# A change to a kernel

A Trainium2 kernel in Tile. Each change is traced through the code before it is run; then its result is given, and at the end why.

## The inputs

From the reference program:

~~~python
D_MODEL = 2048
BATCH = 1
SEQ = 1024
DEPTH = 1
ATTN_HEAD_DIM = 64
ATTN_WIDTH = D_MODEL // 2
ATTN_HEADS = ATTN_WIDTH // ATTN_HEAD_DIM
ATTN_KV_HEADS = ATTN_HEADS // 4
ATTN_GROUP = ATTN_HEADS // ATTN_KV_HEADS
ATTN_KV_COLS = ATTN_KV_HEADS * ATTN_HEAD_DIM
WINDOW = 128
BLOCK = 128
HALO = -(-WINDOW // BLOCK)
N_BUCKETS = 32
MAX_DISTANCE = 128
RET_WIDTH = D_MODEL - ATTN_WIDTH
RET_HEADS = 8
RET_VAL_DIM = RET_WIDTH // RET_HEADS
RET_KEY_DIM = RET_VAL_DIM // 2
RET_QK_COLS = RET_HEADS * RET_KEY_DIM
CHUNK = 128
ROPE_BASE = 10000.0
MIX_WIDTH = ATTN_WIDTH + RET_WIDTH
SPLIT_SIZES = (ATTN_WIDTH, ATTN_KV_COLS, ATTN_KV_COLS, ATTN_WIDTH,
               RET_QK_COLS, RET_QK_COLS, RET_WIDTH, RET_WIDTH)
IN_WIDTH = sum(SPLIT_SIZES)
EPS = 1e-6
kernel_name = 'hymba_swa_retention_block'
_drawn_inputs = setup_inputs
def setup_inputs(seed: int = 0) -> dict:
    key = jax.random.key(seed)
    ks = jax.random.split(key, 12)
    f32 = jnp.float32
    x = jax.random.normal(ks[0], (BATCH, SEQ, D_MODEL), f32)
    norm_w = 1.0 + 0.02 * jax.random.normal(ks[1], (DEPTH, D_MODEL), f32)
    w_in = jax.random.normal(ks[2], (DEPTH, D_MODEL, IN_WIDTH), f32) * D_MODEL ** -0.5
    attn_sink = 0.5 * jax.random.normal(ks[3], (DEPTH, ATTN_HEADS), f32)
    rel_bias = 0.1 * jax.random.normal(ks[4], (N_BUCKETS, ATTN_HEADS), f32)
    attn_out_norm_w = 1.0 + 0.02 * jax.random.normal(ks[5], (DEPTH, ATTN_WIDTH), f32)
    scales = jnp.log(2.0 ** (5.0 + jnp.arange(RET_HEADS, dtype=f32)) - 1.0)
    ret_decay_fwd = scales[None] + 0.05 * jax.random.normal(ks[6], (DEPTH, RET_HEADS), f32)
    ret_decay_bwd = scales[None] + 0.05 * jax.random.normal(ks[7], (DEPTH, RET_HEADS), f32)
    ret_gn_w = 1.0 + 0.02 * jax.random.normal(ks[8], (DEPTH, RET_WIDTH), f32)
    w_out = jax.random.normal(ks[9], (DEPTH, MIX_WIDTH, D_MODEL), f32) * MIX_WIDTH ** -0.5
    final_norm_w = 1.0 + 0.02 * jax.random.normal(ks[10], (D_MODEL,), f32)
    return {'x': x, 'norm_w': norm_w, 'w_in': w_in, 'attn_sink': attn_sink,
            'rel_bias': rel_bias, 'attn_out_norm_w': attn_out_norm_w,
            'ret_decay_fwd': ret_decay_fwd, 'ret_decay_bwd': ret_decay_bwd,
            'ret_gn_w': ret_gn_w, 'w_out': w_out, 'final_norm_w': final_norm_w}
def setup_inputs(seed=0):
    import zlib
    import numpy as np
    out = dict(_drawn_inputs(seed))
    spreads = {}
    factors = {'attn_sink': 8.0, 'attn_out_norm_w': 7.398, 'ret_gn_w': 8.0, 'final_norm_w': 2.863}
    for name, (base, spread) in spreads.items():
        noise = np.random.default_rng([zlib.crc32(name.encode()), seed]).standard_normal(out[name].shape)
        drawn = base * np.exp(spread * noise) if base else spread * noise
        out[name] = __import__('jax').numpy.asarray(drawn.astype(out[name].dtype))
    for name, factor in factors.items():
        out[name] = (out[name] * factor).astype(out[name].dtype)
    return out
~~~

## The kernel

This version passes the check below. Parts that the changes do not touch are left out, as marked.

~~~python
from collections import deque
from contextlib import ExitStack
import concourse.bass as bass
import concourse.tile as tile
from concourse import mybir
from concourse._compat import with_exitstack
from concourse.masks import make_identity
F32 = mybir.dt.float32
F32R = mybir.dt.float32r
AF = mybir.ActivationFunctionType
ALU = mybir.AluOpType
PSUM = bass.MemoryType.PSUM
DRAM = bass.MemoryType.DRAM
S, D, E = 1024, 2048, 5632
NK = D // 128
NT = S // 128
EPS = 1e-6
ATT, RET = 0, 1024
NT2 = 6
# ... lines 20 to 29 stand in the diff
    V, A, G, T, SP = nc.vector, nc.scalar, nc.gpsimd, nc.tensor, nc.sync
    dram = ctx.enter_context(tc.tile_pool(name="dram", bufs=1, space=DRAM))
    gd = dram.tile([2048, S], F32, name="gd")
    md = dram.tile([2048, S], F32, name="md")
    mpd = dram.tile([8, 128, 2, S], F32, name="mpd")
    kd = dram.tile([256, S], F32, name="kd")
    vd = dram.tile([4, 128, 8, 64], F32, name="vd")
    br = dram.tile([16, 512], F32, name="br")
    bd = dram.tile([16, 128, 512], F32, name="bd")
    dd = dram.tile([8, 128, 128], F32, name="dd")
# ... lines 40 to 47 stand in the diff
    hp = ctx.enter_context(tc.tile_pool(name="h", bufs=1))
    wp = ctx.enter_context(tc.tile_pool(name="w", bufs=1))
    com = ctx.enter_context(tc.tile_pool(name="com", bufs=1))
# ... lines 51 to 57 stand in the diff
    nsink = cp.tile([128, 16], F32, name="nsink")
    sink = cp.tile([128, 16], F32, name="sink")
    kdec = cp.tile([128, 16], F32, name="kdec")
    cdec = cp.tile([128, 16], F32, name="cdec")
# ... lines 62 to 65 left out
    phase = [stp]
    def nm(p):
        cnt[0] += 1
        return f"{p}{cnt[0]}"
    pend, given, serial = deque(), {}, {}
    def out_of(pool, shape, dt, tag, bufs):
        n = given[tag] = given.get(tag, -1) + 1
        last = max((k for k, x in enumerate(pend) if x[2][0] == tag and x[2][1] <= n - bufs), default=-1)
        for _ in range(last + 1):
            pend.popleft()[1]()
        t = pool.tile(shape, dt, tag=tag, name=nm(tag + "_"), bufs=bufs)
        serial[t.name] = (tag, n)
        return t
    def store(dst, src, t, then=None, delay=7):
        def go():
            SP.dma_start(dst, src)
            if then is not None:
                then()
        pend.append((pt[0] + delay, go, serial[t.name]))
    def flush(everything=False):
        while pend and (everything or pend[0][0] <= pt[0]):
            pend.popleft()[1]()
    def t2(dt=F32):
        return out_of(com, [128, 512], dt, "t2", NT2)
    def et_(tag):
# ... lines 91 to 102 stand in the diff
        return ps.tile([128, 512], F32, tag=tag, name=nm("ps" + tag), bufs=bufs)
    def pS():
        return psum("ST", 3)
    def pT():
        return psum("ST", 3)
    def pO():
        return psum("O", 1)
    def pM():
        return [psum("Ma", 2), psum("Ma", 2), psum("Mb", 2), psum("Mb", 2)]
    def tt(eng, o, x, y, op):
        eng.tensor_tensor(o, x, y, op)
    def stt(eng, o, x, s, y, op0, op1):
        eng.scalar_tensor_tensor(o, x, s, y, op0, op1)
    def split(o_hi, o_lo, x, eng=None):
        A.copy(o_hi, x)
        tt(eng or V, o_lo, x, o_hi.bitcast(F32), ALU.subtract)
    def rsqrt_small(v, k, tag, bufs=1):
        y = small(k, tag + "y", bufs)
        t = small(k, tag + "t", bufs)
        tt(G, y, v, mhalf[:, :k], ALU.pow)
        newton(t, v, y)
        return y, t
# ... lines 125 to 128 left out
    def col_to_rows(col, dst):
        for h in range(2):
            p = pS()
            for i in range(4):
                c = 4 * h + i
                T.matmul(
                    p[:, 128 * i : 128 * i + 128],
                    col[:, c : c + 1].to_broadcast([128, 128]),
                    ident,
                    start=(i == 0),
                    stop=True,
                    skip_group_check=True,
# ... lines 141 to 163 stand in the diff
        while queue and n > 0:
            g, wait = queue[0]
            if wait is not None:
                if callable(wait):
                    if not wait():
                        return
                elif step[0] < wait:
                    return
            try:
                r = next(g)
            except StopIteration:
                queue.popleft()
# ... lines 176 to 182 stand in the diff
        if pt[0] >= due[0]:
# ... lines 184 to 189 stand in the diff
    def drain(queue, until):
        while until not in done:
            if not queue:
                flush(True)
                if until is None or until in done:
                    return
            g, _ = queue[0]
            try:
                queue[0] = (g, next(g))
            except StopIteration:
                queue.popleft()
    xraw, xrest = {}, {}
    def t4():
        return out_of(stp, [128, 1024], F32, "t4", 5)
    def x_load(k):
        if k < NK:
            xraw[k] = t4()
            if k:
                SP.dma_start(xraw[k], a["xT"][k])
            else:
                for z in range(2):
# ... lines 211 to 217 stand in the diff
        if k < NK:
            r = xraw.pop(k)
            n = nw[:, k : k + 1]
            if k >= 14:
                for z in range(2):
                    for part in range(2):
                        xrest[k, part, z] = rt(F32R)
            for z in (0, 512) if k == 0 or k >= 14 else (0,):
                z1 = z + 512 if k == 0 or k >= 14 else 1024
                hi, lo, x = hx(k, 0, z, z1), hx(k, 1, z, z1), r[:, z:z1]
# ... lines 228 to 232 left out
    rb = []
# ... lines 234 to 237 left out
        SP.dma_start(sink, bass.AP(tensor=sb.tensor, offset=sb.offset, ap=[[0, 128], [1, 16]]))
# ... lines 239 to 266 left out
        tiles = {}
# ... lines 268 to 280 left out
        s2 = ssq.rearrange("p (t h) -> p t h", h=2)
# ... lines 282 to 285 left out
        for _ in range(7):
# ... lines 287 to 290 left out
        apace[0] = 2.7
        yield
    def decay():
# ... lines 294 to 306 left out
        u, z, z2, acc, lg = (small(24, n) for n in ("lu", "lz", "lz2", "lacc", "lg"))
# ... lines 308 to 342 left out
        for p in range(4):
            t = t2()
            o = t[:, 0:256]
            A.activation(o[:, 0:128], ab[:, 256:384], AF.Exp, scale=lg[:, 16 + p : 17 + p])
            A.activation(o[:, 128:256], ab[:, 384:512], AF.Exp, scale=lg[:, 20 + p : 21 + p])
# ... lines 348 to 390 stand in the diff
        for b, t in enumerate(tiles):
            et, hf = b // 2, b % 2
            stt(V, t, t, 0.125, rb[hf], ALU.mult, ALU.mult)
            store(kd[128 * et : 128 * et + 128, 512 * hf : 512 * hf + 512], t, t)
            yield
    def q_post(i, tiles):
        for b, t in enumerate(tiles):
            et, hf = b // 2, b % 2
            for part in range(2):
                x = t2(F32R)
                if part == 0:
                    A.copy(x, t)
                    hi = x
                else:
                    tt(V, x, t, hi.bitcast(F32), ALU.subtract)
                last = (lambda: done.add(("qa", i))) if b == 3 and part else None
                store(qsd[2 * i + et, part, :, 512 * hf : 512 * hf + 512], x.bitcast(F32), x, last)
            yield
    def rope_post(i, tiles):
        for b, t in enumerate(tiles):
            et, hf = b // 2, b % 2
# ... lines 412 to 429 stand in the diff
        att = phase[0]
        def k4(dt):
            return att.tile([128, 1024], dt, tag="k4", name=nm("k4_"), bufs=3)
        kh, kl, vs = k4(F32R), k4(F32R), k4(F32R)
        bias, qj, P, PT, st = {}, {}, {}, {}, {}
        def load_bias(h):
            bias[h] = att.tile([128, 384], F32, tag="bias", name=nm("bias"), bufs=3)
# ... lines 437 to 453 left out
        for hf in range(2):
# ... lines 455 to 532 left out
    def attn_sum(g):
        for kk in (2 * g, 2 * g + 1):
            for hf in range(2):
                sl = slice(512 * hf, 512 * hf + 512)
                x, y = t2(), t2()
                for part, z in ((0, x), (1, y)):
# ... lines 539 to 544 stand in the diff
                if kk:
                    A.activation(y, x, AF.Square)
                    tt(G, acc[0][:, sl], acc[0][:, sl], y, ALU.add)
                else:
# ... lines 549 to 554 stand in the diff
            T.matmul(
                p[:, 2 * t : 2 * t + 2], acc[0][:, 128 * t : 128 * t + 128], ones,
                start=(t == 0), stop=True, skip_group_check=True,
            )
        V.tensor_scalar(v, p[:, 0:16].rearrange("p (t z) -> p t z", z=2)[:, :, 0], 1.0 / 1024, EPS, ALU.mult, ALU.add)
        y, t = rsqrt_small(v, 8, "an")
        tt(V, y, y, t, ALU.mult)
        for _ in range(5):
# ... lines 563 to 568 left out
    def ret_job(p):
# ... lines 570 to 711 left out
            (),
            ((o_tr, 1, 1),),
        ):
# ... lines 715 to 754 stand in the diff
        if count[kind, i] == 4:
            done.add((kind, i))
    def evac(u, b, p, st):
        kind, i = STD[u]
        hf = b % 2
        d = t2()
        if kind in ("va", "vr"):
# ... lines 762 to 773 left out
            if kind == "vr":
                dst = vrd[i, :, 2 * b : 2 * b + 2, :]
                store(dst, d.rearrange("p (c e) -> p c e", c=2), d, lambda: one_more("vr", i))
        elif kind == "ka":
            (V.tensor_copy if b % 2 else A.copy)(d, p)
        else:
# ... lines 780 to 790 stand in the diff
    x_load(1)
    w_load(1)
    x_load(2)
    x_load(3)
    G.memset(ones, 1.0)
    A.copy(ones[:, 0:1], ones[:, 1:2])
    w_split(0)
    x_split(0)
    x_split(1)
# ... lines 800 to 809 stand in the diff
    def attention(g):
        yield ready(("qa", g), ("bias", g), "att")
        yield from attn_job(g)
# ... lines 813 to 818 stand in the diff
    for u, (kind, i) in enumerate(STD):
        if u == 2:
            drain(aux, "rows")
        banks = [pS(), pS(), pT(), pO()] if u in (2, 4) else pM()
        st = []
        last_u = u == NS - 1
        for pos in range(NK):
# ... lines 826 to 834 left out
            if u == U_ATT and pos == 0:
                drain(aux, "decay")
                flush(True)
                ph_ctx.close()
                phase[0] = ph_ctx.enter_context(tc.tile_pool(name="att", bufs=1, reuse_waits="tile"))
                acc[0] = phase[0].tile([128, 1024], F32, tag="acc", name="acc")
                done.add("att")
                for g in range(1, 4):
                    aux.append((bias_copies(g), None))
# ... lines 844 to 849 stand in the diff
                        c_split(r)
                for r in range(2 * pos - 4, 2 * pos - 2):
                    c_load(0, r)
            wh, wl = wsp[wi]
            first, last = pos == 0, pos == NK - 1
            for b in range(4):
                p = banks[b]
# ... lines 857 to 872 left out
                if last:
                    if u >= 1:
                        drain(aux, "rb")
                    evac(u, b, p, st)
                point()
            if kk == 1:
                del wsp[wi]
        if kind == "ka":
            post.append((k_post(st), None))
        elif kind == "qa":
# ... lines 883 to 1176 stand in the diff
    first = np.array([12, 16, 23, 32, 46, 64, 91])
    large = 8 + np.searchsorted(first, n, side="right")
    bucket = np.where(n < 8, n, large) + np.where(np.arange(512) > 255, 16, 0)
# ... lines 1180 to 1203 left out
def _layout(i):
# ... lines 1205 to 1208 left out
    qa, ka, va, ga, qr, kr, vr, gr = 0, 1024, 1280, 1536, 2560, 3072, 3584, 4608
    def columns(kind, n):
        if kind == "qk":
            return np.concatenate([w[:, qr + 128 * n : qr + 128 * n + 128], w[:, kr + 128 * n : kr + 128 * n + 128]], axis=1)
        c0 = {"qa": qa, "ka": ka, "va": va, "ga": ga, "vr": vr, "gr": gr}[kind] + 256 * n
        c = w[:, c0 : c0 + 256]
        return c[:, paired(256)] if kind == "ga" else c
# ... lines 1216 to 1234 stand in the diff
        "attn_sink": np.asarray(i["attn_sink"]),
        "rel_bias": np.asarray(i["rel_bias"]),
        "ret_decay_fwd": np.asarray(i["ret_decay_fwd"]),
        "ret_decay_bwd": np.asarray(i["ret_decay_bwd"]),
        "final_norm_w": np.asarray(i["final_norm_w"]),
# ... lines 1240 to 1257 left out
~~~

## The check

Each version is built for the chip and then run in the instruction-level simulator with its race detector on. The run must end, and the outputs must be finite and agree with the reference within bounds. A version can fail by a data race, a semaphore race, a deadlock, NaN or inf, wrong values, a read of memory that it has not written, or a refusal by the build. The simulator fills memory that was never written with NaN and refuses most reads of bytes that still belong to an earlier tile. Tile gives a tile its slot at its first write; tiles of one tag take their slots in the order in which the code first writes them, while other ready work may be reordered; a deadlock over slots is found when the kernel is built. The race detector takes semaphore waits and drains, with what follows from them, as order. Queue order serves between TensorE's matmuls and transposes, except in the row-tile case below; on another engine it does not order a compute instruction's write after an earlier compute instruction's read, whatever the distance. It also counts as data races, when nothing orders them, two engines on one PSUM bank and 32-partition quadrant, reads included; two matmuls from different row tiles of one tiling mode into one bank and quadrant; and two Pool instructions in which different Q7 cores both read or both write the same 16 partitions, the cores being counted from each operand's start partition. A wait on an engine's compute instruction covers its earlier compute instructions. Most reads of SBUF or PSUM bytes last written under another tensor's name are refused, padding included.

## Change 1, to the kernel above

~~~diff
--- before.py
+++ after.py
@@ -20,10 +20,17 @@
 STD = [("ka", 0), ("va", 0), ("qa", 0), ("qa", 1), ("qa", 2), ("qa", 3)]
 for _p in range(4):
     STD += [("qk", _p), ("vr", _p)]
-FAST = [("ga", _p) for _p in range(4)] + [("gr", _p) for _p in range(4)]
-U_ATT = 5
-NS, NF = len(STD), len(FAST)
+STD += [("ga", _p) for _p in range(4)] + [("gr", _p) for _p in range(4)]
+U_ATT, U_RET = 5, 15
+NS = len(STD)
 W_STD = 8 * NS
+W_OUT = [
+    (f, u, p, j)
+    for f in range(2)
+    for u in range(2)
+    for p in ((0, 1, 2, 3, 6, 4, 5) if f and u else (0, 1, 2, 3, 4, 6, 5))
+    for j in range(4)
+]
 @with_exitstack
 def hybrid_block(ctx: ExitStack, tc: tile.TileContext, a: dict, out: bass.AP):
     nc = tc.nc
@@ -40,8 +47,9 @@
     qdd = dram.tile([4, 128, 2, 128], F32, name="qdd")
     rbd = dram.tile([128, S], F32, name="rbd")
     qsd = dram.tile([8, 2, 128, S], F32, name="qsd")
-    cd = dram.tile([2, 28, 128, 512], F32, name="cd")
-    yd = dram.tile([NF, 4, 128, 512], F32, name="yd")
+    cd = dram.tile([2, 4, 4, 128, 512], F32, name="cd")
+    wd = dram.tile([2, 2, 4, 4, 128, 512], F32, name="wd")
+    yd = dram.tile([2, 16, 128, 512], F32, name="yd")
     rqk = dram.tile([4, 2, 128, S], F32, name="rqk")
     vrd = dram.tile([4, 128, 8, 256], F32, name="vrd")
     cp = ctx.enter_context(tc.tile_pool(name="const", bufs=1))
@@ -51,7 +59,9 @@
     ps = ctx.enter_context(tc.tile_pool(name="ps", bufs=1, space=PSUM))
     ph_ctx = ctx.enter_context(ExitStack())
     stp = ph_ctx.enter_context(tc.tile_pool(name="start", bufs=1))
-    hT = hp.tile([128, 28, 1024], F32R, name="hT")
+    def h4(n, dt=F32R):
+        return hp.tile([128, 4, 1024], dt, tag=f"h{n}", name=f"h{n}{'r' if dt == F32R else 'f'}", bufs=1)
+    H = [h4(n) for n in range(7)]
     ident = cp.tile([128, 128], F32, name="ident")
     nw = cp.tile([128, NK], F32, name="nw")
     ew = cp.tile([128, 16], F32, name="ew")
@@ -91,12 +101,12 @@
         return out_of(com, [128, 512], F32, tag, 2 if tag == "e12" else 1)
     def rt(dt):
         return wp.tile([128, 512], dt, tag="r", name=nm("r"), bufs=8)
+    wide = [None]
     def wpair(i):
-        return w_high(), w_low()
-    def w_high():
-        return wp.tile([128, 512], F32R, tag="wh", name=nm("wh"), bufs=3)
-    def w_low():
-        return wp.tile([128, 512], F32R, tag="wl", name=nm("wl"), bufs=4)
+        pool = wp if wide[0] is None or i % 2 else wide[0]
+        return tuple(pool.tile([128, 512], F32R, tag=t, name=nm(t), bufs=2) for t in ("wh", "wl"))
+    def wc_():
+        return out_of(com, [128, 512], F32, "wc", 3)
     def small(k, tag, bufs=1):
         return phase[0].tile([128, k], F32, tag=tag, name=nm(tag), bufs=bufs)
     def psum(tag, bufs):
@@ -141,23 +151,52 @@
                 )
             A.copy(dst[h], p)
     wraw, wsp = {}, {}
-    n_w = [W_STD]
+    n_w = W_STD + len(W_OUT)
     def w_src(i):
-        if i >= W_STD:
-            return a["w_out"][(i - W_STD) % 64]
-        u, j = divmod(i, 8)
-        return a["w_in"][8 * u + (j + 7) % 8 if u == NS - 1 else i]
+        if i < W_STD:
+            u, j = divmod(i, 8)
+            return a["w_in"][8 * u + (j + 7) % 8 if u == NS - 1 else i]
+        f, u, p, j = W_OUT[i - W_STD]
+        return wd[f, u, p - 2, j] if 2 <= p <= 5 else quarter(f, u, j, {0: 0, 1: 2, 6: 3}[p])
+    def quarter(f, u, j, q):
+        return a["w_out"][16 * (2 * u + q % 2) + 8 * f + j + 4 * (q // 2)]
     def w_load(i):
-        if i < n_w[0] and i not in wraw and i not in wsp:
+        if i < n_w and i not in wraw and i not in wsp:
             r = et_(("e11", "e21")[i % 2] if i < W_STD else ("e11", "e22", "e21", "e12")[i % 4])
             SP.dma_start(r, w_src(i))
             wraw[i] = r
     def w_split(i):
-        if i < n_w[0] and i not in wsp:
+        if i < n_w and i not in wsp:
             hi, lo = wpair(i)
-            split(hi, lo, wraw.pop(i), G if i < W_STD else V)
+            split(hi, lo, wraw.pop(i), V if i >= W_STD and W_OUT[i - W_STD][0] else G)
             wsp[i] = (hi, lo)
-    jobs, aux, post = deque(), deque(), deque()
+    def w_combine(f):
+        for u in range(2):
+            for j in range(4):
+                x, y = wc_(), wc_()
+                SP.dma_start(x, quarter(f, u, j, 1))
+                SP.dma_start(y, quarter(f, u, j, 0))
+                yield
+                yield
+                tt(V, y, x, y, ALU.subtract)
+                store(wd[f, u, 1, j], y, y)
+                z = wc_()
+                SP.dma_start(z, quarter(f, u, j, 3))
+                yield
+                yield
+                tt(V, x, z, x, ALU.subtract)
+                store(wd[f, u, 2, j], x, x)
+                tt(V, z, z, y, ALU.subtract)
+                store(wd[f, u, 0, j], z, z)
+                yield
+                v = wc_()
+                SP.dma_start(v, quarter(f, u, j, 2))
+                yield
+                yield
+                tt(V, v, v, z, ALU.subtract)
+                store(wd[f, u, 3, j], v, v)
+                yield
+    jobs, aux, post, slow = deque(), deque(), deque(), deque()
     step = [0]
     done = set()
     def pump(queue, n):
@@ -176,7 +215,7 @@
                 continue
             queue[0] = (g, r)
             n -= 1
-    pt, due, pace, adue, apace = [0], [0], [3.1], [0], [2.0]
+    pt, due, pace, adue, apace = [0], [0], [3.2], [0], [2.0]
     def point():
         pt[0] += 1
         flush()
@@ -184,6 +223,8 @@
             due[0] = max(due[0], pt[0] - 1) + pace[0]
             pump(jobs, 1)
         pump(post, 1)
+        if pt[0] % 5 == 0:
+            pump(slow, 1)
         if pt[0] >= adue[0]:
             adue[0] = max(adue[0], pt[0] - 1) + apace[0]
             pump(aux, 1)
@@ -211,7 +252,7 @@
                     SP.dma_start(xraw[k][:, 512 * z : 512 * z + 512], a["xT"][k][:, 512 * z : 512 * z + 512])
     def hx(k, part, c0, c1):
         if k < 14:
-            return hT[:, 2 * k + part, c0:c1]
+            return H[k // 2][:, 2 * (k % 2) + part, c0:c1]
         z = c0 // 512
         return xrest[k, part, z][:, c0 - 512 * z : c1 - 512 * z]
     def x_split(k):
@@ -348,43 +389,6 @@
             store(qdd[p], o.rearrange("p (d i) -> p d i", d=2), t, (lambda: done.add("decay")) if p == 3 else None)
             if p % 2:
                 yield
-    def combine(ph):
-        loaded = {}
-        def load(j):
-            loaded[j] = [t4() for _ in range(2)]
-            for y in range(2):
-                SP.dma_start(loaded[j][y], a["xT"][8 * ph + 4 * y + j])
-        load(0)
-        yield
-        load(1)
-        yield
-        for j in range(4):
-            b = []
-            for y in range(2):
-                k = 8 * ph + 4 * y + j
-                for z in range(2):
-                    b.append(loaded[j][y][:, 512 * z : 512 * z + 512])
-                    stt(V, b[-1], b[-1], nw[:, k : k + 1], rb[z], ALU.mult, ALU.mult)
-                yield
-            b11, b12, b21, b22 = b
-            for p, x, y in ((0, b11, 0), (6, b22, 1), (1, b21, 1)):
-                store(cd[ph, 4 * p + j], x, loaded[j][y])
-            def less(p, x, y):
-                c = out_of(stp, [128, 512], F32, "crow", 8)
-                tt(V, c, x, y, ALU.subtract)
-                last = (lambda: done.add(("built", ph))) if (j, p) == (3, 5) else None
-                store(cd[ph, 4 * p + j], c, c, last)
-                return c
-            c1 = less(3, b12, b11)
-            yield
-            c2 = less(2, b22, c1)
-            yield
-            less(4, b22, b12)
-            yield
-            less(5, b21, c2)
-            if j + 2 < 4:
-                load(j + 2)
-            yield
     def k_post(tiles):
         while "rb" not in done:
             yield
@@ -412,18 +416,27 @@
             sl = slice(512 * hf, 512 * hf + 512)
             cs = et_("e22")
             SP.dma_start(cs, a["cos"][:, sl])
-            for _ in range(4):
+            for _ in range(3):
                 yield
             sh = t2()
             V.stream_shuffle(sh, t, [z ^ 1 for z in range(32)])
             tt(G, t, t, cs, ALU.mult)
+            for _ in range(4):
+                yield
             sn = et_("e22")
             SP.dma_start(sn, a["sin"][:, sl])
-            for _ in range(5):
+            for _ in range(6):
                 yield
             tt(V, sh, sh, sn, ALU.mult)
             tt(V, t, t, sh, ALU.add)
             store(rqk[i, et, :, sl], t, t, lambda: one_more("qk", i))
+            yield
+    def g_post(kind, i, tiles):
+        for b, t in enumerate(tiles):
+            et, hf = b // 2, b % 2
+            A.activation(t, t, AF.Silu)
+            c = (0 if kind == "ga" else 8) + 2 * i + et
+            store(gd[128 * c : 128 * c + 128, 512 * hf : 512 * hf + 512], t, t, lambda: one_more(kind, i))
             yield
     acc = [None]
     def attn_job(g):
@@ -539,6 +552,7 @@
                     SP.dma_start(z, mpd[kk, 64 * part : 64 * part + 64, :, sl].rearrange("d h t -> (d h) t"))
                 yield
                 yield
+                yield
                 tt(V, x, x, y, ALU.add)
                 last = (lambda: done.add(("sum", g))) if kk % 2 and hf else None
                 store(md[128 * kk : 128 * kk + 128, sl], x, x, last)
@@ -549,6 +563,8 @@
                     A.activation(acc[0][:, sl], x, AF.Square)
                 yield
     def attn_norm():
+        for _ in range(5):
+            yield
         v = small(8, "anv")
         p = pS()
         for t in range(8):
@@ -715,40 +731,49 @@
             for f, *args in todo:
                 f(*args)
             yield
-    omix = {}
-    def orow(r, part):
-        return hT[:, r, 512 * part : 512 * part + 512] if r < 28 else omix[r][part]
-    mixing = deque()
     def premix(kk):
         for hf in range(2):
             sl = slice(512 * hf, 512 * hf + 512)
-            r, g, n = t2(), t2(), t2()
+            r, g = t2(), t2()
             SP.dma_start(r, md[128 * kk : 128 * kk + 128, sl])
             SP.dma_start(g, gd[128 * kk : 128 * kk + 128, sl])
-            SP.dma_start(n, rbd[:, sl])
-            yield
-            yield
-            tt(G, g, g, n, ALU.mult)
+            if kk < 8:
+                n = t2()
+                SP.dma_start(n, rbd[:, sl])
+                yield
+                yield
+                tt(G, g, g, n, ALU.mult)
             yield
             yield
             stt(V, r, r, ew[:, kk : kk + 1], g, ALU.mult, ALU.mult)
-            store(md[128 * kk : 128 * kk + 128, sl], r, r, (lambda: done.add(("pre", kk))) if hf else None)
-    def mixed_load(kk, hf):
-        r, g = t2(), None
-        sl = slice(512 * hf, 512 * hf + 512)
-        SP.dma_start(r, md[128 * kk : 128 * kk + 128, sl])
-        if kk >= 8:
-            g = t2()
-            SP.dma_start(g, gd[128 * kk : 128 * kk + 128, sl])
-        mixing.append((kk, hf, r, g))
-    def mixed_row():
-        kk, hf, r, g = mixing.popleft()
-        if g is not None:
-            stt(V, r, r, ew[:, kk : kk + 1], g, ALU.mult, ALU.mult)
-        row = 16 * hf + kk
-        if row >= 28:
-            omix[row] = (rt(F32R), rt(F32R))
-        split(orow(row, 0), orow(row, 1), r)
+            store(md[128 * kk : 128 * kk + 128, sl], r, r, (lambda: done.add(("pre", kk))) if hf else None, 2)
+    def q_mix(f, j, q):
+        kk = 8 * f + j + 4 * (q % 2)
+        return md[128 * kk : 128 * kk + 128, 512 * (q // 2) : 512 * (q // 2) + 512]
+    def combine(f, j):
+        yield ready(("pre", 8 * f + j), ("pre", 8 * f + 4 + j))
+        q = [t2() for _ in range(4)]
+        for n in (0, 2, 3, 1):
+            SP.dma_start(q[n], q_mix(f, j, n))
+        yield
+        yield
+        yield
+        c = t2()
+        tt(V, c, q[0], q[2], ALU.subtract)
+        store(cd[f, 2, j], c, c, None, 2)
+        tt(V, q[2], q[2], q[3], ALU.add)
+        store(cd[f, 1, j], q[2], q[2], None, 2)
+        yield
+        tt(V, q[0], q[2], q[0], ALU.subtract)
+        store(cd[f, 0, j], q[0], q[0], None, 2)
+        tt(V, q[1], q[1], q[0], ALU.subtract)
+        store(cd[f, 3, j], q[1], q[1], lambda: done.add(("comb", f, j)), 2)
+        yield
+    def row_src(f, r):
+        p, j = divmod(r, 4)
+        if p in (2, 3, 4, 6):
+            return cd[f, {2: 0, 3: 1, 4: 2, 6: 3}[p], j]
+        return q_mix(f, j, {0: 0, 1: 1, 5: 3}[p])
     count = {}
     def one_more(kind, i):
         count[kind, i] = count.get((kind, i), 0) + 1
@@ -780,11 +805,11 @@
             tt(V, d, p, rb[hf], ALU.mult)
         st.append(d)
     staged = {}
-    def c_load(ph, r):
+    def c_load(f, r):
         staged[r] = t2()
-        SP.dma_start(staged[r], cd[ph, r])
+        SP.dma_start(staged[r], row_src(f, r))
     def c_split(r):
-        split(hT[:, r, 0:512], hT[:, r, 512:1024], staged.pop(r))
+        split(H[r // 4][:, r % 4, 0:512], H[r // 4][:, r % 4, 512:1024], staged.pop(r))
     SP.dma_start(nw, a["nw"])
     w_load(0)
     x_load(0)
@@ -800,10 +825,10 @@
     aux.append((setup(), 2))
     aux.append((sumsq(), 9))
     aux.append((bias_rows(), None))
-    aux.append((combine(0), None))
     aux.append((bias_copies(0), None))
-    aux.append((combine(1), None))
     aux.append((decay(), None))
+    slow.append((w_combine(0), 16))
+    slow.append((w_combine(1), None))
     att_open = [False]
     def ready(*names):
         return lambda: all(n in done for n in names)
@@ -813,6 +838,9 @@
     def after(gen, *names):
         yield ready(*names)
         yield from gen
+    def retention(p):
+        yield ready(("qk", p), ("vr", p), "ret")
+        yield from ret_job(p)
     for g in range(4):
         jobs.append((attention(g), None))
     jobs.append((after(attn_norm(), ("sum", 3)), None))
@@ -844,6 +872,23 @@
                 for g in range(4):
                     aux.append((after(attn_sum(g), ("attn", g)), None))
                 apace[0] = 3.0
+            if u == U_RET and pos == 0:
+                drain(jobs, ("attn", 3))
+                drain(aux, ("sum", 3))
+                drain(jobs, "attn_norm")
+                flush(True)
+                ph_ctx.close()
+                phase[0] = ph_ctx.enter_context(tc.tile_pool(name="ret", bufs=1, reuse_waits="tile"))
+                done.add("ret")
+                pace[0], apace[0] = 3.8, 2.4
+                for g in range(4):
+                    jobs.append((retention(g), None))
+                for c in range(8):
+                    aux.append((after(premix(c), ("ga", c // 2)), None))
+                for j in range(4):
+                    aux.append((combine(0, j), None))
+            if last_u and pos == 2:
+                drain(aux, ("comb", 0, 3))
             if last_u and pos >= 2:
                 for r in range(2 * pos - 6, 2 * pos - 4):
                     if r >= 0:
@@ -883,294 +928,187 @@
             post.append((q_post(i, st), None))
         elif kind == "qk":
             post.append((rope_post(i, st), None))
-    raws, sums, ready_w, banks, outs = {}, {}, {}, {}, {}
-    def raw_load(q, names):
-        if q < 2 * NF:
-            for x in names:
-                raws[q, x] = rt(F32)
-                SP.dma_start(raws[q, x], a["w_fast"][q, x])
-    loads = {}
-    for q in range(2 * NF):
-        loads[q, 2], loads[q, 4] = [(q + 1, (0, 1))], [(q + 1, (2, 3))]
-    def prep_sums(q, p):
-        eng = V if q >= NF else G
-        if p == 2:
-            s1, s2 = rt(F32), rt(F32)
-            sums[q] = (s1, s2)
-            tt(eng, s1, raws[q, 2], raws[q, 3], ALU.add)
-            tt(eng, s2, s1, raws[q, 0], ALU.subtract)
-        elif p == 4:
-            w2 = raws[q, 2]
-            tt(eng, w2, raws[q, 0], w2, ALU.subtract)
-    def prep(q, p):
-        src = {0: raws[q, 0], 1: raws[q, 1], 4: raws.get((q, 2)), 5: raws.get((q, 3))}.get(p)
-        if src is None:
-            src = sums[q][0 if p == 3 else 1]
-        hi, lo = wpair(q)
-        split(hi, lo, src, G)
-        ready_w[q, p] = (hi, lo)
-        if p == 2:
-            tt(V if q >= NF else G, src, raws[q, 1], src, ALU.subtract)
-        for at, names in loads.get((q, p), ()):
-            raw_load(at, names)
-    def multiply(q, p):
-        if p in (0, 1, 3):
-            banks[q, "abc"[(0, 1, 3).index(p)]] = psum("Ma" if p == 0 else "Mb", 2)
-        bank = banks[q, {0: "a", 2: "a", 4: "a", 5: "a", 1: "b", 3: "c", 6: "c"}[p]]
-        wh, wl = ready_w.pop((q, p))
-        for j in range(4):
-            ws = slice(128 * j, 128 * j + 128)
-            hh, hl = hT[:, 4 * p + j, 0:512], hT[:, 4 * p + j, 512:1024]
-            T.matmul(bank, wh[:, ws], hh, start=(j == 0 and p in (0, 1, 3)), stop=False, skip_group_check=True)
-            T.matmul(bank, wh[:, ws], hl, start=False, stop=False, skip_group_check=True)
-            T.matmul(bank, wl[:, ws], hh, start=False, stop=(j == 3), skip_group_check=True)
-            point()
-    def partial(q, b):
-        if (q, b) not in outs:
-            outs[q, b] = et_(("e11", "e12", "e21", "e22")[b])
-            if q >= NF:
-                SP.dma_start(outs[q, b], yd[q - NF, b])
-        return outs[q, b]
-    def collect(q, p):
-        x, ph = q % NF, q // NF
-        ba, bb, bc = (banks.get((q, c)) for c in "abc")
-        def take(b, bank):
-            o = partial(q, b)
-            if ph:
-                tt(V, o, bank, o, ALU.add)
-            else:
-                A.copy(o, bank)
-            return o
-        if p == 0:
-            take(0, ba)
-        elif p == 1:
-            tt(V, outs[q, 0], bb, outs[q, 0], ALU.add)
-            deliver(q, 0)
-        elif p == 2:
-            take(1, ba)
-        elif p == 4:
-            o = take(3, ba)
-            tt(V, o, bc, o, ALU.add)
-            deliver(q, 3)
-        elif p == 5:
-            take(2, ba)
-            deliver(q, 2)
-        elif p == 6:
-            tt(V, outs[q, 1], bc, outs[q, 1], ALU.add)
-            deliver(q, 1)
-    def deliver(q, b):
-        t = outs.pop((q, b))
-        if q < NF:
-            store(yd[q, b], t, t)
-            return
-        kind, i = FAST[q - NF]
-        et, hf = b // 2, b % 2
-        sl = slice(512 * hf, 512 * hf + 512)
-        def finished():
-            one_more(kind, i)
-        A.activation(t, t, AF.Silu)
-        c = (0 if kind == "ga" else 8) + 2 * i + et
-        store(gd[128 * c : 128 * c + 128, sl], t, t, finished)
-    slots = []
-    for q in range(2 * NF + 2):
-        for qq, p in ((q, 0), (q - 1, 4), (q, 1), (q - 1, 6), (q, 2), (q - 1, 5), (q, 3)):
-            if 0 <= qq < 2 * NF:
-                slots.append((qq, p))
-    LAST = 2 * NF - 1
-    def retention(p):
-        yield ready(("qk", p), ("vr", p), "ret")
-        yield from ret_job(p)
-    raw_load(0, (0, 1, 2, 3))
-    prep(*slots[0])
+        elif kind in ("ga", "gr"):
+            post.append((g_post(kind, i, st), None))
     for r in range(26, 28):
         c_split(r)
-    prep_sums(*slots[2])
-    prep(*slots[1])
+    drain(jobs, ("ret", 3))
+    drain(slow, None)
+    drain(post, None)
+    flush(True)
+    ph_ctx.close()
+    outp = phase[0] = wide[0] = ph_ctx.enter_context(tc.tile_pool(name="outp", bufs=1, reuse_waits="tile"))
+    fw = outp.tile([128, D], F32, name="fw")
+    s_ = a["final_norm_w"]
+    SP.dma_start(fw, bass.AP(tensor=s_.tensor, offset=s_.offset, ap=[[0, 128], [1, D]]))
+    E = {}
+    squares, yrows = {}, {}
+    def y_block(u, e, t):
+        tok, c0 = 512 * (e // 2) + 128 * t, 1024 * u + 512 * (e % 2)
+        return slice(tok, tok + 128), slice(c0, c0 + 512)
+    def e_load(f, u, e):
+        if f and u and e >= 2:
+            yrows[e] = h4(e - 2, F32)
+        for t in range(4):
+            if f and u and e < 2:
+                d = rt(F32)
+            elif f and u:
+                d = yrows[e][:, t, 0:512]
+            elif f and e == 2 and t:
+                d = wc_()
+            else:
+                d = out_of(outp, [128, 512], F32, "acc", 13)
+            rows, cols = y_block(u, e, t)
+            SP.dma_start(d, yd[u, 4 * e + t] if f else a["x"][rows, cols])
+            E[f, u, e, t] = d
+    def e_done(f, u, e, t):
+        d = E[f, u, e, t]
+        if not f:
+            store(yd[u, 4 * e + t], d, d)
+            return
+        tt8 = 4 * (e // 2) + t
+        if tt8 not in squares:
+            squares[tt8] = small(4, "yq", 8)
+        c = 2 * u + e % 2
+        x = t2()
+        A.activation(x, d, AF.Square, accum_out=squares[tt8][:, c : c + 1])
+        if not u or e == 3:
+            _, cols = y_block(u, e, t)
+            weigh.append((d, cols))
+    weigh = deque()
+    def finish(e2, t):
+        v = small(1, "fv", 2)
+        V.tensor_reduce(v, squares[4 * e2 + t], mybir.AxisListType.X, ALU.add)
+        V.tensor_scalar(v, v, 1.0 / D, EPS, ALU.mult, ALU.add)
+        y, w = rsqrt_small(v, 1, "f", 2)
+        tt(V, y, y, w, ALU.mult)
+        for u, e in ((0, 2 * e2), (0, 2 * e2 + 1), (1, 2 * e2), (1, 2 * e2 + 1)):
+            d = E[1, u, e, t]
+            rows, cols = y_block(u, e, t)
+            if not u or e == 3:
+                A.activation(d, d, AF.Copy, scale=y)
+            else:
+                stt(V, d, d, y, fw[:, cols], ALU.mult, ALU.mult)
+            SP.dma_start(out[rows, cols], d)
+    def finish_last(p):
+        e, t = 2, 3
+        d = E[1, 1, e, t]
+        rows, cols = y_block(1, e, t)
+        v0, v = small(1, "fv0"), small(1, "fv", 2)
+        q4 = squares[7]
+        tt(V, v0, q4[:, 0:1], q4[:, 1:2], ALU.add)
+        tt(V, v0, v0, q4[:, 3:4], ALU.add)
+        V.tensor_scalar(v0, v0, 1.0 / D, EPS, ALU.mult, ALU.add)
+        h = small(2, "fh")
+        x = t2()
+        for z in range(2):
+            c = slice(256 * z, 256 * z + 256)
+            tt(V, d[:, c], p[:, c], d[:, c], ALU.add)
+            A.activation(x[:, c], d[:, c], AF.Square, accum_out=h[:, z : z + 1])
+        stt(V, v, h[:, 0:1], 1.0 / D, v0, ALU.mult, ALU.add)
+        stt(V, v, h[:, 1:2], 1.0 / D, v, ALU.mult, ALU.add)
+        y, w = rsqrt_small(v, 1, "f", 2)
+        tt(V, d, d, fw[:, cols], ALU.mult)
+        tt(V, y, y, w, ALU.mult)
+        for n, (u, e) in enumerate(((0, 2), (1, 3), (0, 3), (1, 2))):
+            d = E[1, u, e, 3]
+            rows, cols = y_block(u, e, 3)
+            if n % 2 == 0:
+                A.activation(d, d, AF.Copy, scale=y)
+            else:
+                V.tensor_scalar(d, d, y, None, ALU.mult)
+            SP.dma_start(out[rows, cols], d)
+    for j in range(4):
+        for kk in (8 + j, 12 + j):
+            aux.append((premix(kk), None))
+        if j:
+            aux.append((combine(1, j - 1), None))
+    aux.append((combine(1, 3), None))
+    apace[0] = 1.3
     step[0] = 16 * NS
-    old, coming, mix_next = deque(), deque(), [0]
-    for n, (q, p) in enumerate(slots):
-        if n + 2 < len(slots):
-            prep(*slots[n + 2])
-        if n + 3 < len(slots):
-            prep_sums(*slots[n + 3])
-        if n + 1 < len(slots):
-            q1, p1 = slots[n + 1]
-            if q1 >= NF and p1 in (0, 2, 4, 5):
-                partial(q1, {0: 0, 2: 1, 4: 3, 5: 2}[p1])
-        multiply(q, p)
-        collect(q, p)
-        for _ in range(2):
-            if old and old[0][0] <= n:
-                c_split(old.popleft()[1])
-            if coming:
-                r = coming.popleft()
+    coming = deque()
+    xset = None
+    into = {0: (0,), 1: (0,), 2: (1,), 3: (3,), 4: (3,), 5: (2,), 6: (1,)}
+    e_load(0, 0, 0)
+    nprod = len(W_OUT) // 4
+    for n in range(nprod):
+        f, u, p, _ = W_OUT[4 * n]
+        final = f == 1 and u == 1
+        if p == 0:
+            sets = ([psum("Ma", 2), psum("Ma", 2), psum("Mb", 2), psum("Mb", 2)], [pS(), pS(), pT(), pO()])
+            X, Y = sets if (2 * f + u) % 2 == 0 else sets[::-1]
+        banks = Y if p in (1, 3, 6) else X
+        if p == 0:
+            e_load(f, u, 1)
+        elif p == 2:
+            e_load(f, u, 3)
+        elif p == 3:
+            e_load(f, u, 2)
+        elif p == 6 and (f, u) != (1, 1):
+            e_load(*((f, 1) if not u else (1, 0)), 0)
+        if (f, u, p) == (0, 1, 0):
+            drain(aux, ("comb", 1, 3))
+            flush(True)
+        def done_with(t):
+            e = into[p][0]
+            if final and p == 5 and t == 3:
+                finish_last(banks[t])
+                return
+            d = E[f, u, e, t]
+            tt(V, d, banks[t], d, ALU.add)
+            if p in (1, 5) or (p == 4) or (p == 6):
+                e_done(f, u, e, t)
+            if final and p == 5:
+                finish(1, t)
+        def products(j, t):
+            wh, wl = wsp[W_STD + 4 * n + j]
+            hh, hl = (H[p][:, j, 512 * z + 128 * t : 512 * z + 128 * t + 128] for z in range(2))
+            fresh = j == 0 and p in (0, 1, 3)
+            T.matmul(banks[t], hh, wh, start=fresh, stop=False, skip_group_check=True)
+            T.matmul(banks[t], hh, wl, start=False, stop=False, skip_group_check=True)
+            T.matmul(banks[t], hl, wh, start=False, stop=(j == 3), skip_group_check=True)
+        def stream(i):
+            w_split(i + 1)
+            w_load(i + 2)
+            w_load(i + 3)
+        if final and p == 5:
+            for j in range(4):
+                stream(W_STD + 4 * n + j)
+            while weigh:
+                d, cols = weigh.popleft()
+                tt(V, d, d, fw[:, cols], ALU.mult)
+            for t in range(4):
+                for j in range(4):
+                    products(j, t)
+                    point()
+                done_with(t)
+        else:
+            for j in range(4):
+                stream(W_STD + 4 * n + j)
+                for t in range(4):
+                    products(j, t)
+                    if j == 3:
+                        done_with(t)
+                    point()
+                if coming and (f, u) == (0, 1):
+                    c_split(coming.popleft())
+                if weigh:
+                    d, cols = weigh.popleft()
+                    tt(V, d, d, fw[:, cols], ALU.mult)
+        for j in range(4):
+            wsp.pop(W_STD + 4 * n + j)
+        if (f, u) == (0, 1):
+            while coming:
+                c_split(coming.popleft())
+            for r in range(4 * p, 4 * p + 4):
                 c_load(1, r)
-                old.append((n + 1, r))
-        if q == NF - 1:
-            coming.extend(4 * p + j for j in range(4))
-        if (q, p) == (1, 2):
-            drain(jobs, ("attn", 3))
-            drain(aux, ("sum", 3))
-            drain(jobs, "attn_norm")
-            flush(True)
-            ph_ctx.close()
-            phase[0] = ph_ctx.enter_context(tc.tile_pool(name="ret", bufs=1, reuse_waits="tile"))
-            done.add("ret")
-            pace[0], apace[0] = 3.3, 2.0
-            for g in range(4):
-                jobs.append((retention(g), None))
-            for kk in range(8):
-                aux.append((after(premix(kk), ("ga", kk // 2)), None))
-        if n >= slots.index((LAST, 0)):
-            stage = n - slots.index((LAST, 0))
-            if stage == 0:
-                drain(aux, ("pre", 7))
-            for _ in range(2):
-                kk = mix_next[0]
-                if kk >= 14 or (kk >= 12 and ("gr", 2) not in done):
-                    break
-                mix_next[0] += 1
-                if kk >= 8:
-                    drain(jobs, ("ret", (kk - 8) // 2))
-                mixed_load(kk, 0)
-                if len(mixing) > 1:
-                    mixed_row()
-        if (q, p) == (LAST, 6):
-            n_w[0] = W_STD + 112
-            w_load(W_STD)
-            w_load(W_STD + 1)
-            w_split(W_STD)
-    assert mix_next[0] == 14, mix_next
-    while mixing:
-        mixed_row()
-    base = 16 * NS
-    outp = None
-    half1 = deque(range(16))
-    for hf in range(2):
-        ys = []
-        for cb in range(4):
-            un = 4 * hf + cb
-            if un == 7:
-                break
-            banks4 = pM() if un % 2 == 0 else [pS(), pS(), pT(), pO()]
-            for k in range(NK):
-                s = 16 * un + k
-                step[0] = base + s
-                wi = W_STD + s
-                w_split(wi + 1)
-                w_load(wi + 2)
-                w_load(wi + 3)
-                if un == 0 and k == 9:
-                    drain(jobs, ("ret", 3))
-                    mixed_load(14, 0)
-                    mixed_load(15, 0)
-                if un == 0 and k == 11:
-                    mixed_row()
-                    mixed_row()
-                if un == 0 and k == 14:
-                    ph_ctx.close()
-                    outp = phase[0] = ph_ctx.enter_context(tc.tile_pool(name="outp", bufs=1, reuse_waits="tile"))
-                    fw = outp.tile([128, D], F32, name="fw")
-                    s_ = a["final_norm_w"]
-                    SP.dma_start(fw, bass.AP(tensor=s_.tensor, offset=s_.offset, ap=[[0, 128], [1, D]]))
-                wh, wl = wsp.pop(wi)
-                mhs, mls = orow(16 * hf + k, 0), orow(16 * hf + k, 1)
-                for b in range(4):
-                    p = banks4[b]
-                    mh, ml = mhs[:, 128 * b : 128 * b + 128], mls[:, 128 * b : 128 * b + 128]
-                    T.matmul(p, mh, wh, start=(k == 0), stop=False)
-                    T.matmul(p, mh, wl, start=False, stop=False)
-                    T.matmul(p, ml, wh, start=False, stop=(k == NK - 1))
-                    if k == NK - 1:
-                        evac_out(nc, a, outp, ys, hf, cb, b, p, nm, t2)
-                    point()
-                if un and hf == 0 and (half1 or mixing) and k % 2:
-                    if half1:
-                        mixed_load(half1.popleft(), 1)
-                    if len(mixing) > 1 or not half1:
-                        mixed_row()
-                if un >= 4 and un <= 6:
-                    i0 = 16 * (un - 4) + k
-                    if i0 % 3 == 0 and i0 // 3 < 16:
-                        kk = i0 // 3
-                        r = t2()
-                        SP.dma_start(r, a["w_out"][48 + kk])
-                        split(hT[:, kk, 0:512], hT[:, kk, 512:1024], r, G)
-        if hf == 0:
-            aux.append((finish_out(nc, ys, [0, 1, 2, 3], fw, out, hf, rsqrt_small, small), None))
-        else:
-            for b in range(4):
-                p = psum("Ma" if b < 2 else "Mb", 2)
-                for k in range(NK):
-                    mh = orow(16 + k, 0)[:, 128 * b : 128 * b + 128]
-                    ml = orow(16 + k, 1)[:, 128 * b : 128 * b + 128]
-                    wh, wl = hT[:, k, 0:512], hT[:, k, 512:1024]
-                    T.matmul(p, mh, wh, start=(k == 0), stop=False)
-                    T.matmul(p, mh, wl, start=False, stop=False)
-                    T.matmul(p, ml, wh, start=False, stop=(k == NK - 1))
-                if b < 3:
-                    evac_out(nc, a, outp, ys, hf, 3, b, p, nm, t2)
-                    for _ in finish_out(nc, ys, [b], fw, out, hf, rsqrt_small, small):
-                        pass
-                else:
-                    finish_last(nc, a, outp, ys[b], p, fw, out, rsqrt_small, small, nm, t2)
-def evac_out(nc, a, outp, ys, hf, cb, b, p, nm, t2):
-    if cb == 0:
-        y = outp.tile([128, D], F32, tag="y", name=nm("y"), bufs=4)
-        q = outp.tile([128, 4], F32, tag="yq", name=nm("yq"), bufs=8)
-        ys.append((y, q))
-    y, q = ys[b]
-    r = t2()
-    tok = 512 * hf + 128 * b
-    sl = slice(512 * cb, 512 * cb + 512)
-    nc.sync.dma_start(r, a["x"][tok : tok + 128, sl])
-    nc.vector.tensor_tensor(y[:, sl], p, r, ALU.add)
-    nc.scalar.activation(r, y[:, sl], AF.Square, accum_out=q[:, cb : cb + 1])
-def finish_out(nc, ys, which, fw, out, hf, rsqrt_small, small):
-    V = nc.vector
-    for b in which:
-        y, q = ys[b]
-        v = small(1, "fv")
-        V.tensor_reduce(v, q, mybir.AxisListType.X, ALU.add)
-        V.tensor_scalar(v, v, 1.0 / D, EPS, ALU.mult, ALU.add)
-        r, t = rsqrt_small(v, 1, "f")
-        V.tensor_tensor(r, r, t, ALU.mult)
-        tok = 512 * hf + 128 * b
-        for cb in range(4):
-            sl = slice(512 * cb, 512 * cb + 512)
-            V.scalar_tensor_tensor(y[:, sl], y[:, sl], r, fw[:, sl], ALU.mult, ALU.mult)
-            nc.sync.dma_start(out[tok : tok + 128, sl], y[:, sl])
-            yield
-def finish_last(nc, a, outp, yq, p, fw, out, rsqrt_small, small, nm, t2):
-    V, A = nc.vector, nc.scalar
-    y, q = yq
-    tok = S - 128
-    r = t2()
-    nc.sync.dma_start(r, a["x"][tok : tok + 128, 1536:2048])
-    v0, v = small(1, "fv0"), small(1, "fv")
-    V.tensor_reduce(v0, q[:, 0:3], mybir.AxisListType.X, ALU.add)
-    V.tensor_scalar(v0, v0, 1.0 / D, EPS, ALU.mult, ALU.add)
-    for cb in range(3):
-        sl = slice(512 * cb, 512 * cb + 512)
-        V.tensor_tensor(y[:, sl], y[:, sl], fw[:, sl], ALU.mult)
-    h = small(2, "fh")
-    for z in range(2):
-        sl, c = slice(1536 + 256 * z, 1792 + 256 * z), slice(256 * z, 256 * z + 256)
-        V.tensor_tensor(y[:, sl], p[:, c], r[:, c], ALU.add)
-        nc.scalar.activation(r[:, c], y[:, sl], AF.Square, accum_out=h[:, z : z + 1])
-    sl = slice(1536, 2048)
-    V.scalar_tensor_tensor(v, h[:, 0:1], 1.0 / D, v0, ALU.mult, ALU.add)
-    V.scalar_tensor_tensor(v, h[:, 1:2], 1.0 / D, v, ALU.mult, ALU.add)
-    s, t = rsqrt_small(v, 1, "f")
-    V.tensor_tensor(s, s, t, ALU.mult)
-    V.tensor_tensor(y[:, sl], y[:, sl], fw[:, sl], ALU.mult)
-    for cb in (0, 2, 1, 3):
-        sl = slice(512 * cb, 512 * cb + 512)
-        if cb < 2:
-            A.activation(y[:, sl], y[:, sl], AF.Copy, scale=s)
-        else:
-            V.tensor_scalar(y[:, sl], y[:, sl], s, None, ALU.mult)
-        nc.sync.dma_start(out[tok : tok + 128, sl], y[:, sl])
+                coming.append(r)
+        if (f, u, p) == (1, 0, 0):
+            while coming:
+                c_split(coming.popleft())
+        if final and p == 6:
+            for t in range(4):
+                finish(0, t)
 def _constants():
     import numpy as np
     n = np.abs(np.arange(512) - 255)
@@ -1216,19 +1154,12 @@
     def paired(n):
         return np.arange(n).reshape(-1, 2, 64).transpose(0, 2, 1).reshape(-1)
     units = [columns(*u).reshape(8, 2, 128, 256).transpose(0, 2, 1, 3).reshape(8, 128, 512) for u in STD]
-    fast = [
-        columns(*u).reshape(2, 2, 4, 128, 2, 128)[h].transpose(3, 0, 2, 1, 4).reshape(2, 2, 128, 512)
-        for h in range(2)
-        for u in FAST
-    ]
-    fast = [f.reshape(4, 128, 512) for f in fast]
     ew = np.concatenate([np.asarray(i["attn_out_norm_w"])[0][paired(1024)], np.asarray(i["ret_gn_w"])[0]])
     wo = np.concatenate([wo[:1024][paired(1024)], wo[1024:]])
     d = {
         "x": x,
         "xT": np.ascontiguousarray(x.T).reshape(NK, 128, S),
         "w_in": np.concatenate(units, axis=0),
-        "w_fast": np.stack(fast),
         "w_out": np.ascontiguousarray(wo.reshape(16, 128, 4, 512).transpose(2, 0, 1, 3)).reshape(64, 128, 512),
         "nw": np.ascontiguousarray(np.asarray(i["norm_w"])[0].reshape(NK, 128).T),
         "ew": np.ascontiguousarray(ew.reshape(16, 128).T),
~~~

### Trace

1. Inventory.
- Unit list: `STD` gains eight gate units, so `NS` is 6+8+8 = 22 and `W_STD` = 176. `W_OUT` lists 2·2·7·4 = 112 weight rows.
- DRAM: `cd`, `wd` and `yd` are reshaped.
- SBUF: `hT` becomes seven `H` tiles (tags h0..h6, bufs 1). Weight pairs drop to 2 `wh` and 2 `wl` per pool. A new tag `wc` has 3 slots.
- Weights: `w_combine` builds sums on the queue `slow`; `w_src` and `quarter` pick the source.
- Old `combine` and tag `crow` are removed. `rope_post` yields are respaced, `g_post` is new, and `attn_sum` and `attn_norm` get extra yields.
- `premix`, `combine(f, j)` and `row_src` write `md` and `cd`.
- The phase change moves to `u == U_RET`.
- The fast-gate loop and the old output loop go; a seven-product output loop comes, using eight PSUM banks, pool `outp` and tags `acc`, `r`, `wc`, h0, h1.

2. Is the algebra right? For activations, `q_mix` bit 0 is the k half and bit 1 the token half: q0..q3 = A11, A12, A21, A22. `combine` stores A11−A21 in `cd[f,2]`, S1 = A21+A22 in 1, S2 = S1−A11 in 0, A12−S2 in 3. For weights bit 0 is the column half and bit 1 the k half: T1 = B12−B11 in wd 1, B22−B12 in 2, T2 = B22−T1 in 0, B21−T2 in 3. `row_src` and `w_src` pair p0 A11·B11, p1 A12·B21, p2 S2·T2, p3 S1·T1, p4 (A11−A21)(B22−B12), p5 A22(B21−T2), p6 (A12−S2)B22.

3. Accumulation: X takes p0, p2, p4, p5 and Y takes p1, then p3 (fresh) and p6. `into` gives e0 = P0+P1, e1 = (P0+P2)+(P3+P6), e3 = P3+(P0+P2+P4), e2 = P0+P2+P4+P5. These are C11, C12, C22 and C21, and `y_block` places them so. Putting p6 before p4 in the final unit touches only Y. Values hold.

4. PSUM: Ma 2, Mb 2, ST 3 and O 1 make eight banks. `fresh` is true at j == 0 of p0, p1, p3, one tile per bank, so the cleared zero region never covers another sum; the Trainium skill's PSUM page says a flagged first matmul clears its whole bank. A later `start=False` on X follows V's read of the same tile, an order Tile inserts. The next unit swaps X and Y; its X uses the old Y banks, last read at p6, before p5.

5. Does a `c_split` overwrite rows still needed? In the last unit k runs 14, 15, 0..13, so k = r//2 is at pos r//2+2, while row r is split at pos r//2+3, after its matmuls. Rows 26 and 27 follow the loop. For f = 1, rows 4p..4p+3 are loaded after product p of (0,1) and split in the next product; rows 20..23 are split after (1,0,0), before p = 5 there. Closed by program order on `H`.

6. `h4(e - 2, F32)`: e = 3 takes h1 at p == 2, after H[1]'s last use at p1; e = 2 takes h0 at p == 3. Only columns 0:512 are loaded and only those are read. No stale name is reached.

7. `drain` ignores a yielded `ready`. Can `combine` then read `md` before the `premix` stores are issued? Premix for kk < 8 takes 9 steps, a pair 18 × 2.4 = 43 points, inside a 64-point unit. The last pair starts shortly after unit 18 begins and ends near that unit's end. Four combines of 6 steps need 58 points, so `("comb", 0, 3)` comes in unit 19; the drain in unit 21 finds it done. For f = 1: 8·4+4·6 = 56 steps at 1.3 is 73 points, against 7·16 = 112 before (0,1,0). Both drains are idle on these counts.

8. `w_combine`: eight yields per j, 16 groups, 128 steps every 5 points: 640 points of 1408, and `drain(slow, None)` backs it. With three `wc` slots, x, y, z are live; v needs one, and the stores of y then x are emitted first. The first `wd` read is at W_STD+8, inside the output loop, after `flush(True)`.

9. t2 has 6 slots; `combine` holds four and needs `c`. An evacuation's four tiles may fall between. d0 and d1 take the two free slots; their Silu and store need no further t2, so they drain, d2 and d3 follow, then `c`. `premix` is on the same aux queue and so cannot interleave. `attn_sum` and `rope_post` end without a further t2. The t2 use of `ret_job` is left out, so a cycle with it cannot be excluded or shown.

10. `acc` with 13 slots: in f = 0, loading the next e0 at p6 meets e1, e2 and stored e3; the stores need no new tile. In (1,0), e0, e1, e3 and one e2 tile make 13, and three e2 tiles go to `wc`. In (1,1), e0 and e1 take eight `r` slots, free since `xrest` ended with the input projection. `yd` reads follow their stores by many points.

11. Weights: `stream(i)` splits i+1 and loads i+2, i+3; tags by i % 4 differ. Final p5 keeps four pairs, two in `wp` and two in `outp`. The STD loop's own load and split lines are left out; its opening loads 0 and 1 and splits 0, which fits a one-ahead split.

12. Endgame: `weigh` pops one per j. The (1,0) tiles are weighed before `finish(0, t)`; e3's remainder in `while weigh`. `finish` uses plain scaling only for `not u or e == 3`, matching. `finish_last` reads square columns 0, 1, 3 and adds column 2 through `h`. All were written.

13. Space: `wp` loses 6 KiB (3+4 slots to 2+2) and `wc` adds 6. `outp` holds fw 8192 + acc 26624 + pairs 8192 = 43008 bytes, against 40960 before. H is 114688, `wp` 24576, and com's printed tags 12288+10240+6144 = 28672. The sum is 210944 of about 212992, leaving 2048 for constants and small tiles; the constants are partly left out, so this total cannot be completed.

14. Phase switch: `u == 15` drains attention, sums and norm and flushes before closing the pool, as `acc[0]` needs. GpSimd operands in the new lines are SBUF only. The gates reach `gd` with a count of four before `("ga", i)` is set.

15. Forecast: no printed line fails. The riskiest new access is `combine` reading `md`, closed by `yield ready(("pre", ...))` with the counts in step 7. Remaining doubt lies in the tight space and t2 sharing with the unseen retention job; a pass is expected.

Verdict before the run: it passes the check (chance of passing: 68 in 100).

### Result

The version passed the check. It also gave the right result on a Trainium2 chip.

## Why change 1 passed

A near version produced NaN or inf:

~~~text
NonfiniteError: wd_69 has 65536 nan elements, 100%
~~~

From that version to this one:

~~~diff
--- before.py
+++ after.py
@@ -171,8 +171,8 @@
             split(hi, lo, wraw.pop(i), V if i >= W_STD and W_OUT[i - W_STD][0] else G)
             wsp[i] = (hi, lo)
-    def w_combine(f, us, tile):
-        for u in us:
+    def w_combine(f):
+        for u in range(2):
             for j in range(4):
-                x, y = tile(), tile()
+                x, y = wc_(), wc_()
                 SP.dma_start(x, quarter(f, u, j, 1))
                 SP.dma_start(y, quarter(f, u, j, 0))
@@ -181,5 +181,5 @@
                 tt(V, y, x, y, ALU.subtract)
                 store(wd[f, u, 1, j], y, y)
-                z = tile()
+                z = wc_()
                 SP.dma_start(z, quarter(f, u, j, 3))
                 yield
@@ -190,5 +190,5 @@
                 store(wd[f, u, 0, j], z, z)
                 yield
-                v = tile()
+                v = wc_()
                 SP.dma_start(v, quarter(f, u, j, 2))
                 yield
@@ -197,5 +197,5 @@
                 store(wd[f, u, 3, j], v, v)
                 yield
-    jobs, aux, post = deque(), deque(), deque()
+    jobs, aux, post, slow = deque(), deque(), deque(), deque()
     step = [0]
     done = set()
@@ -216,5 +216,5 @@
             queue[0] = (g, r)
             n -= 1
-    pt, due, pace, adue, apace = [0], [0], [3.4], [0], [2.0]
+    pt, due, pace, adue, apace = [0], [0], [3.2], [0], [2.0]
     def point():
         pt[0] += 1
@@ -224,4 +224,6 @@
             pump(jobs, 1)
         pump(post, 1)
+        if pt[0] % 5 == 0:
+            pump(slow, 1)
         if pt[0] >= adue[0]:
             adue[0] = max(adue[0], pt[0] - 1) + apace[0]
@@ -826,5 +828,6 @@
     aux.append((bias_copies(0), None))
     aux.append((decay(), None))
-    aux.append((w_combine(0, (0, 1), wc_), None))
+    slow.append((w_combine(0), 16))
+    slow.append((w_combine(1), None))
     att_open = [False]
     def ready(*names):
@@ -931,4 +934,5 @@
         c_split(r)
     drain(jobs, ("ret", 3))
+    drain(slow, None)
     drain(post, None)
     flush(True)
@@ -1071,4 +1075,7 @@
             for j in range(4):
                 stream(W_STD + 4 * n + j)
+            while weigh:
+                d, cols = weigh.popleft()
+                tt(V, d, d, fw[:, cols], ALU.mult)
             for t in range(4):
                 for j in range(4):
~~~

The easiest break is a `wd` block that no line writes. In the output loop `w_src` returns `wd[f, u, p - 2, j]` for products 2 to 5, so both halves `f` must be built. Here `slow.append((w_combine(0), 16))` and `slow.append((w_combine(1), None))` build them. `drain(slow, None)` runs the queue empty and flushes, and `flush(True)` follows, all before the loop's first load of `wd`.

The near version's only builder call is `aux.append((w_combine(0, (0, 1), wc_), None))`. It covers both `u` of `f` = 0 only; `wd[1]` is never written. That half-0 generator is complete by then: it stands ahead of the `attn_sum` jobs in `aux`, which `drain(aux, ("sum", 3))` exhausts. The first bad read is therefore likely `wd[1, 0, 0, 0]`, product 2 of (1, 0). The message fits: 65536 elements is 128 × 512, exactly one block, and 100% is NaN, as memory never written is in the simulator. That rule comes from the check's statement. Tile can order a read only after a write that exists.

The near version also lacked `while weigh:` before the final product 5. With only the one pop at the end of product 4, after its tiles are appended, three of the four e3 tiles would miss `fw`. That part is not run.

The trace in hindsight. Step 8 decided it: eight yields in each of 16 groups makes 128 steps, 640 of 1408 points, so both halves are built, with `drain(slow, None)` behind them. Step 12 names the `while weigh` that the near version lacked. Step 1 is wrong in two small points: `wd` is a new DRAM tile, not a reshaped one, and `row_src` writes nothing; it only returns the source that `c_load` reads.

Step 9 is false where it says `attn_sum` and `rope_post` "end without a further t2": `rope_post` takes `sh = t2()` for each of four tiles, and `attn_sum` takes two in each of four passes. Neither meets `combine(0, j)`: `("sum", 3)` is drained at `U_RET`, and the `qk` units come earlier.

Steps 9, 11 and 13 left doubts on left-out lines: `ret_job`'s use of t2, the input loop's loads, and the remaining constants against 2048 bytes. The pass settles all three for this build.

To carry over. When precomputed blocks replace direct loads, list every index the consumer reads, both halves included, and find for each a queued builder and the drain that finishes it before the first load.
